# A change to a kernel

A Trainium2 kernel in Tile for eight cores. Each change is traced through the code before it is run; then its result is given, and at the end why.

## The inputs

From the reference program:

~~~python
D_MODEL = 1024
BATCH = 1
SEQ = 512
DEPTH = 1
CHUNK = 64
N_META = 16
LEAD_PAD = CHUNK - N_META
A_HEADS = 16
A_KV_HEADS = 4
A_GROUP = A_HEADS // A_KV_HEADS
A_HEAD_DIM = 64
WINDOW = 128
WINDOW_CHUNKS = WINDOW // CHUNK
G_HEADS = 8
G_DK = 128
G_DV = 128
CONV_K = 4
FFN_HIDDEN = -(-8 * D_MODEL // (3 * 256)) * 256
ALPHA = (2 * DEPTH) ** 0.25
BETA_INIT = (8 * DEPTH) ** -0.25
A_Q = A_HEADS * A_HEAD_DIM
A_KV = A_KV_HEADS * A_HEAD_DIM
G_QK = G_HEADS * G_DK
G_VW = G_HEADS * G_DV
SPLITS = (A_Q, A_KV, A_KV, G_QK, G_QK, G_VW, G_VW, G_HEADS, G_HEADS, D_MODEL, D_MODEL)
SPLIT_IDX = [int(i) for i in np.cumsum(SPLITS)[:-1]]
PROJ_WIDTH = int(sum(SPLITS))
CONV_CH = 2 * G_QK + G_VW
kernel_name = "hybrid_swa_sink_gdn_gated_merge_deepnorm"
_drawn_inputs = setup_float32
def setup_float32(seed: int = 0) -> dict:
    key = jax.random.key(0)
    ks = jax.random.split(key, 24)
    f32 = jnp.float32
    def nrm(k, shape, scale):
        return jax.random.normal(k, shape, f32) * scale
    dt = jnp.exp(jax.random.uniform(ks[9], (DEPTH, G_HEADS), f32, math.log(1e-3), math.log(1e-1)))
    return {
        'x': nrm(ks[0], (BATCH, SEQ, D_MODEL), 1.0),
        'meta': nrm(ks[1], (N_META, D_MODEL), 1.0),
        'ln_in_g': 1.0 + nrm(ks[2], (D_MODEL,), 0.02),
        'ln_in_b': nrm(ks[3], (D_MODEL,), 0.02),
        'w_in': nrm(ks[4], (DEPTH, D_MODEL, PROJ_WIDTH), D_MODEL ** -0.5),
        'b_in': nrm(ks[5], (DEPTH, PROJ_WIDTH), 0.02),
        'attn_sinks': nrm(ks[6], (DEPTH, A_HEADS), 1.0),
        'conv_w': nrm(ks[7], (DEPTH, CONV_K, CONV_CH), CONV_K ** -0.5),
        'a_log': jnp.log(jax.random.uniform(ks[8], (DEPTH, G_HEADS), f32, 1.0, 16.0)),
        'dt_bias': dt + jnp.log(-jnp.expm1(-dt)),
        'gdn_norm_g': 1.0 + nrm(ks[10], (DEPTH, G_DV), 0.02),
        'w_branch_a': nrm(ks[11], (DEPTH, A_Q, D_MODEL), BETA_INIT * A_Q ** -0.5),
        'w_branch_b': nrm(ks[12], (DEPTH, G_VW, D_MODEL), BETA_INIT * G_VW ** -0.5),
        'w_out': nrm(ks[13], (DEPTH, D_MODEL, D_MODEL), BETA_INIT * D_MODEL ** -0.5),
        'b_out': nrm(ks[14], (DEPTH, D_MODEL), 0.02),
        'ln1_g': 1.0 + nrm(ks[15], (DEPTH, D_MODEL), 0.02),
        'ln1_b': nrm(ks[16], (DEPTH, D_MODEL), 0.02),
        'w_ffn_in': nrm(ks[17], (DEPTH, D_MODEL, 2 * FFN_HIDDEN), D_MODEL ** -0.5),
        'w_ffn_out': nrm(ks[18], (DEPTH, FFN_HIDDEN, D_MODEL), BETA_INIT * FFN_HIDDEN ** -0.5),
        'ln2_g': 1.0 + nrm(ks[19], (DEPTH, D_MODEL), 0.02),
        'ln2_b': nrm(ks[20], (DEPTH, D_MODEL), 0.02),
    }
def setup_float32(seed=0):
    import zlib
    import numpy as np
    out = dict(_drawn_inputs(seed))
    spreads = {}
    factors = {'meta': 4.492,
     'ln_in_b': 2.799,
     'b_in': 8.0,
     'attn_sinks': 200.0,
     'gdn_norm_g': 27.684,
     'b_out': 3.285,
     'ln1_g': 2.746,
     'ln1_b': 2.758,
     'ln2_g': 22.744,
     'ln2_b': 23.696,
     'w_branch_a': 5.884}
    for name, (base, spread) in spreads.items():
        noise = np.random.default_rng([zlib.crc32(name.encode()), seed]).standard_normal(out[name].shape)
        drawn = base * np.exp(spread * noise) if base else spread * noise
        out[name] = __import__('jax').numpy.asarray(drawn.astype(out[name].dtype))
    for name, factor in factors.items():
        out[name] = (out[name] * factor).astype(out[name].dtype)
    return out
def setup_inputs():
    return {k: jnp.asarray(v).astype(jnp.bfloat16) for k, v in setup_float32(0).items()}
~~~

## The kernel

This version passes the check below. Parts that the changes do not touch are left out, as marked.

~~~python
from concourse import mybir
import concourse.bass as bass
BF = mybir.dt.bfloat16
F32 = mybir.dt.float32
AF = mybir.ActivationFunctionType
ALU = mybir.AluOpType
AX = mybir.AxisListType
GROUPS = [list(range(8))]
ALL = ("core_a", "core_b", "hbm")
ALPHA = 2.0 ** 0.25
NEG = -1.0e30
TAGS = {"w_k": ("w2k", 7), "w_v": ("w2k", 7), "w_q": ("w2k", 7), "w_aq": ("w2k", 7), "w_ga": ("w2k", 7), "w_gb": ("w2k", 7), "w_z": ("w2k", 7),
        "Y": ("Y", 4), "TT": ("TT", 4), "Tn": ("Tn", 2), "sg": ("sg", 2),
        "kTth": ("th", 2), "vTth": ("th", 2), "qTth": ("th", 2),
        "wakd": ("a2k", 3), "Qb": ("a2k", 3), "Pe": ("a2k", 3), "Pn": ("a2k", 3), "PT": ("a2k", 3),
        "tg": ("f2k", 2), "xc": ("f2k", 2), "y": ("f2k", 2),
        "w_branch_a": ("w16k", 1), "part": ("w16k", 1), "tmpA": ("t1", 2)}
def input_shard_spec():
    return {"w_ffn_out": (None, ALL, None), "x": (None, ALL, None), "meta": (ALL, None), "attn_sinks": (None, ALL),
            "dt_bias": (None, ALL), "a_log": (None, ALL)}
class Timed:
    LAT = {"PE": 0.2, "ACT": 0.15, "DVE": 0.15, "POOL": 0.15}
    def __init__(self, eng, name, clk, cur):
        self.eng, self.name, self.clk, self.cur = eng, name, clk, cur
    def cost(self, op, a, k):
        if op == "preload_act_table_set":
            return 1.28
        aps = [x for x in list(a) + list(k.values()) if hasattr(x, "free_size")]
        if not aps:
            return 0.0
        n = 1
        for d_ in aps[0].shape[1:]:
            n *= d_
        psum = any("PSUM" in str(x.space).upper() for x in aps)
        if self.name == "PE":
            return max(0.036, 0.00053 * n)
        if self.name == "ACT":
            cols = sum(hasattr(k.get(x), "free_size") for x in ("bias", "scale"))
            return 0.085 + 0.00072 * n + 0.093 * cols + (0.075 if "accum_out" in k else 0.0)
        if self.name == "DVE":
            if op == "tensor_reduce":
                n = 432
            return 0.065 + (0.00104 if psum else 0.00055) * n
        if ALU.pow in a:
            return 0.35 + 0.158 * n
        return 0.14 + 0.0019 * n
    def __getattr__(self, op):
        f = getattr(self.eng, op)
        def call(*a, **k):
            r = f(*a, **k)
            start = max(self.clk[self.name], self.cur["ready"])
            self.clk[self.name] = start + self.cost(op, a, k)
            self.cur["fin"] = max(self.cur["fin"], self.clk[self.name] + self.LAT[self.name])
            return r
        return call
def kernel(tc, ins, outs):
    nc = tc.nc
    pid = nc.partition_id()
    with tc.sbuf_pool(name="sb", bufs=1) as sb, tc.psum_pool(name="ps", bufs=8) as psm, tc.manual_schedule():
        build(tc, nc, pid, ins, outs[0], sb, psm)
def build(tc, nc, pid, ins, out, sb, psm):
    w_in, b_in = ins["w_in"], ins["b_in"]
    clk = {"PE": 0.0, "ACT": 0.0, "DVE": 0.0, "POOL": 0.0}
    cur = {"ready": 0.0, "fin": 0.0, "puts": [], "rels": []}
    V, S, G, PE, LD = Timed(nc.vector, "DVE", clk, cur), Timed(nc.scalar, "ACT", clk, cur), Timed(nc.gpsimd, "POOL", clk, cur), Timed(nc.tensor, "PE", clk, cur), nc.sync
    uid = [0]
    def T(shape, dt=BF, name="t"):
        uid[0] += 1
        if name in TAGS:
            tag, n_ = TAGS[name]
            return sb.tile(shape, dt, name=f"{name}_{uid[0]}", tag=tag, bufs=n_)
        return sb.tile(shape, dt, name=f"{name}_{uid[0]}")
    def P(dt=F32, name="p"):
        uid[0] += 1
        return psm.tile([128, 512 if dt == F32 else 1024], dt, name=f"{name}_{uid[0]}", tag="bank")
    def mm(o, l, r, start=True, stop=True, **kw):
        return PE.matmul(o, l, r, start=start, stop=stop, **kw)
    def after(inst, on):
        tc.add_manual_dep(inst.ins, on.ins.name, mybir.DependencyInfo(mybir.DependencyClass.Sync, mybir.DependencyReason.DATA), reason="hold")
    cps = lambda o_, i_: S.copy(o_, i_)
    cpv = lambda o_, i_: V.tensor_copy(o_, i_)
    hA, hB = T([128, 8, 264], name="hA"), T([128, 8, 264], name="hB")
    rya, rgt, ybr = T([128, 8, 64], name="rya"), T([128, 8, 128], name="rgt"), T([128, 8, 64], name="ybr")
# ... lines 84 to 101 left out
    with tc.collective(replica_groups=GROUPS, shared_outs=list(dsts.values()), sems=len(dsts)) as cc:
        sem = dict(zip(dsts, cc.sems))
        def send(key, src, **pat):
            inc = cc.remote_dma_broadcast_einops(dsts[key], src, remote_sem=sem[key], **pat)
            cc.wait_inc(sem[key], inc, acquire=[dsts[key]])
# ... lines 107 to 130 left out
        def wsrc(off, width):
            return w_in[0, :, bass.ds(off, width)].rearrange("(k p) c -> p k c", p=128)
        def wload(col0, name):
            t_ = T([128, 8, 128], name=name)
            return t_, LD.dma_start(out=t_[:], in_=wsrc(pid * 128 + col0, 128))
        wv2 = T([128, 8, 66], name="wv2")
        LD.dma_start(out=wv2[:, :, 0:64], in_=wsrc(kv * 64 + 1280, 64))
        for i_ in range(2):
            with nc.allow_non_contiguous_dma(reason="two columns"):
                LD.dma_start(out=wv2[:, :, 64 + i_:65 + i_], in_=wsrc(pid + 5632 + 8 * i_, 1))
            if i_ == 0:
                w_k, _ = wload(2560, "w_k")
# ... lines 143 to 159 left out
        def spin(n, w=512):
            for _ in range(n):
                mm(warm[:, 0:w], wz[:, 0:128], wz[:, 0:w])
        spin(6)
        pl = P(BF, "pl")
        PE.transpose(pl[:, 0:16], rl[:], ident[0:16, 0:16])
        spin(8, 128)
        st = T([66, 2, 6], F32, "st")
        for hf in range(2):
            V.bn_stats(st[:, hf, :], xa[:, hf * 512:(hf + 1) * 512])
        mv = T([66, 2], F32, "mv")
        V.bn_aggr(mv[:], st[:])
        lv = T([66, 2], F32, "lv")
        S.activation(lv[:, 1:2], mv[:, 1:2], AF.Abs_reciprocal_sqrt, bias=eps5[0:66, :])
        cl = T([128, 16], F32, "cl")
        V.tensor_copy(cl[:], pl[:, 0:16])
        xn = [T([66, 512], name="xn") for _ in range(2)]
        hs = [T([128, 4, 66], name="hs") for _ in range(2)]
        px = [P(BF, "px") for _ in range(4)]
        for k0, k1 in ((0, 2), (2, 4), (4, 8)):
            hf = k0 // 4
            V.tensor_scalar(xn[hf][:, k0 * 128 - hf * 512:k1 * 128 - hf * 512], xa[:, k0 * 128:k1 * 128], mv[:, 0:1], lv[:, 1:2], ALU.subtract, ALU.mult)
            for k in range(k0, k1):
                PE.transpose(px[2 * hf + k % 2][:, k % 4 // 2 * 66:(k % 4 // 2 + 1) * 66], xn[hf][:, k % 4 * 128:(k % 4 + 1) * 128], ident[0:66, 0:66])
        for k in range(8):
            hf = k // 4
            d_, s_ = hs[hf][:, k % 4, :], px[2 * hf + k % 2][:, k % 4 // 2 * 66:(k % 4 // 2 + 1) * 66]
            if k % 2:
                last_hs = S.activation(d_, s_, AF.Identity, bias=cl[:, 8 + k:9 + k], scale=cl[:, k:k + 1])
            else:
                V.tensor_scalar(d_, s_, cl[:, k:k + 1], cl[:, 8 + k:9 + k], ALU.mult, ALU.add)
        S.preload_act_table_set("natural_log_exp_and_others")
        for i in range(2):
            send(f"hA{i}", hs[0][:, 2 * i:2 * i + 2, :].rearrange("p k t -> p (k t)"), repeat="R p f -> S p R f")
        send("hB", hs[1][:].rearrange("p k t -> p (k t)"), repeat="R p f -> S p R f")
        hv = [h.rearrange("p r (k t) -> p k r t", t=66) for h in (hA2[0], hA2[1], hB[:])]
        def H(k):
            return hv[min(k // 2, 2)][:, k - 2 * min(k // 2, 2)]
        def hall(k):
            return H(k)[:, :, 0:64]
        def hmeta(k):
            return H(k)[:, :, 64:66]
        def htok(k, r_):
            return H(k)[:, r_, 0:64]
        hmr = T([128, 8, 128], name="hmr")
        def hmr_copy(kh):
            k0, n_ = ((0, 2), (2, 2), (4, 4))[kh]
            V.tensor_copy(hmr[:, k0:k0 + n_, :].rearrange("p k (c r m) -> p k c r m", c=8, m=2),
                          hv[kh][:, :, :, 64:66].unsqueeze(2).to_broadcast([128, n_, 8, 8, 2]))
        pr = P(BF, "pr")
        PE.transpose(pr[:, 0:16], ra[:], ident[0:16, 0:16])
        ca = T([128, 16], F32, "ca")
        V.tensor_copy(ca[:], pr[:, 0:16])
        psk = P(name="psk")
        mm(psk[:, 0:1], onesb[0:1, :], r1[:, 67:68])
        ea = T([128, 1], F32, "ea")
        S.activation(ea[:], psk[:, 0:1], AF.Exp)
        spin(13, 128)
        hmr_copy(0)
        hmr_copy(1)
        dg = T([128, 12, 128], BF, "dg")
        for jc in (1, 2, 0):
            if jc == 2:
                hmr_copy(2)
            for j in range(4):
                V.tensor_scalar(dg[:, j * 3 + jc, :], ident[:], ca[:, 4 + j * 3 + jc:5 + j * 3 + jc], None, ALU.mult)
        U = T([128, 128], BF, "U")
        G.affine_select(U[:], onesb[:], pattern=[[1, 128]], compare_op=ALU.is_ge, fill=0.0, base=0, channel_multiplier=-1)
        SL = T([128, 128], BF, "SL")
        G.affine_select(SL[:], onesb[:], pattern=[[-1, 128]], compare_op=ALU.is_gt, fill=0.0, base=0, channel_multiplier=1)
        NGs = T([128, 128], BF, "NGs")
        G.affine_select(NGs[:], zerob[:], pattern=[[-1, 128]], compare_op=ALU.is_gt, fill=-NEG, base=0, channel_multiplier=1)
        def blockdiag(b, name):
            t_ = T([128, 128], BF, name)
            n = 128 // b
            G.affine_select(t_[:].rearrange("p (a b) -> p a b", b=b), onesb[:].rearrange("p (a b) -> p a b", b=b),
                            pattern=[[-b, n], [0, b]], compare_op=ALU.is_ge, fill=0.0, base=0, channel_multiplier=1)
            G.affine_select(t_[:].rearrange("p (a b) -> p a b", b=b), t_[:].rearrange("p (a b) -> p a b", b=b),
                            pattern=[[b, n], [0, b]], compare_op=ALU.is_ge, fill=0.0, base=b - 1, channel_multiplier=-1)
            return t_
        bd = {b: blockdiag(b, f"bd{b}") for b in (8, 16, 32, 64)}
        bd[128] = onesb
        G.tensor_tensor(mtmp[:], mhalf2[:], mhalf[:], ALU.pow)
        w_v, d_wv = wload(3584, "w_v")
        after(d_wv, last_hs)
        w_q, _ = wload(1536, "w_q")
        w_aq, _ = wload(0, "w_aq")
        w_ak = T([128, 8, 64], name="w_ak")
        LD.dma_start(out=w_ak[:], in_=wsrc(kv * 64 + 1024, 64))
        LD.dma_start(out=rb[0:2, :], in_=b_in[0, 5648:5648 + 2048].rearrange("(k c) -> k c", c=1024)[:, bass.ds(pid * 128, 128)])
        LD.dma_start(out=rb[2:3, :], in_=b_in[0:1, bass.ds(pid * 128, 128)])
        LD.dma_start(out=rb[3:4, 0:64], in_=b_in[0:1, bass.ds(kv * 64 + 1024, 64)])
        LD.dma_start(out=rb[3:4, 64:128], in_=b_in[0:1, bass.ds(kv * 64 + 1024, 64)])
        LD.dma_start(out=rb[4:5, :], in_=ins["gdn_norm_g"][0:1, :])
        LD.dma_start(out=r1[:, 68:70], in_=ins["attn_sinks"][:, :])
        LD.dma_start(out=r1[:, 128:256], in_=b_in[0:1, bass.ds(pid * 128 + 4608, 128)])
        w_ga, _ = wload(5648, "w_ga")
        w_gb, _ = wload(6672, "w_gb")
        w_z, _ = wload(4608, "w_z")
        rw = T([1, 1024], name="rw")
        LD.dma_start(out=rw[:], in_=ins["b_out"][0:1, :])
        pieces = []
        def wfull(name):
            t_ = T([128, 8, 1024], name=name)
            for k in range(0, 8, 2):
                pieces.append(LD.dma_start(out=t_[:, k:k + 2, :], in_=ins[name][0, k * 128:(k + 2) * 128, :].rearrange("(k p) c -> p k c", p=128)))
            return t_
        Wa = wfull("w_branch_a")
        Wb = wfull("w_branch_b")
        Wo = wfull("w_out")
        wfg = T([128, 8, 352], name="wfg")
        wfu = T([128, 8, 352], name="wfu")
        for k in range(0, 8, 4):
            for w_, o_ in ((wfg, 0), (wfu, 2816)):
                pieces.append(LD.dma_start(out=w_[:, k:k + 4, :], in_=ins["w_ffn_in"][0, k * 128:(k + 4) * 128, bass.ds(pid * 352 + o_, 352)].rearrange("(k p) c -> p k c", p=128)))
        wfo = T([128, 3, 1024], name="wfo")
        pieces.append(LD.dma_start(out=wfo[:, 0:2, :], in_=ins["w_ffn_out"][0, 0:256, :].rearrange("(k p) c -> p k c", p=128)))
        pieces.append(LD.dma_start(out=wfo[0:96, 2, :], in_=ins["w_ffn_out"][0, 256:352, :]))
        for i in range(3, len(pieces)):
            after(pieces[i], pieces[i - 3])
        gb1 = T([128, 2, 512], name="gb1")
        gb2 = [T([128, 2, 256], name="gb2") for _ in range(2)]
        rows_ = []
        for i_, n_ in enumerate(("g", "b")):
            for hf in range(2):
                rows_.append(LD.dma_start(out=gb1[hf * 64:(hf + 1) * 64, i_, :], in_=ins["ln1_" + n_][0, hf * 512:(hf + 1) * 512].partition_broadcast(64)))
            for o_ in range(4):
                rows_.append(LD.dma_start(out=gb2[0][o_ * 32:(o_ + 1) * 32, i_, :], in_=ins["ln2_" + n_][0, o_ * 256:(o_ + 1) * 256].partition_broadcast(32)))
            rows_.append(LD.dma_start(out=gb2[1][0:64, i_, :], in_=ins["ln2_" + n_][0].rearrange("(o c) -> o c", c=256).unsqueeze(0).to_broadcast([16, 4, 256])))
        def half(k, s):
            return H(k)[:, 4 * s:4 * s + 4, :]
        pk2 = [P(name="pk") for _ in range(2)]
        def proj_k_part(s, ks):
            for k in ks:
                mm(pk2[s][:, 0:264], w_k[:, k, :], half(k, s), start=(k == 0), stop=(k == 7))
        pav = P(name="pav")
        pavv = pav[:, 0:330].rearrange("p (t c) -> p t c", c=66)
        mm(pavv, onesb[0:1, :], r1[:, 0:66].unsqueeze(1).to_broadcast([1, 5, 66]), stop=False)
        mm(pavv[:, :, 65:66], onesb[0:1, :], r1[:, 66:67].unsqueeze(1).to_broadcast([1, 5, 1]), start=False, stop=False)
        for k0, k1 in ((0, 2), (2, 4), (4, 8)):
            if k0 < 4:
                for s in range(2):
                    proj_k_part(s, range(k0, k1))
            for t in range(5):
                for k in range(k0, k1):
                    if t < 4:
                        for u in range(2):
                            mm(pavv[u * 64:(u + 1) * 64, t, :], htok(k, 2 * t + u), wv2[:, k, :], start=False, stop=False)
                    else:
                        mm(pavv[:, t, :], hmr[:, k, :], wv2[:, k, :], start=False, stop=(k == 7))
        sh, sh_t, threads = {}, {}, []
        for e_ in clk:
            clk[e_] = 0.0
        free = [0.0] * 5
        KEEP = {"m": 0, "f": 1, "d": 2}
        PEN = {0: 0.0, 1: 0.05, 2: 0.1, 3: 0.15, 4: 0.2}
        due = {}
        def spawn(gen, prio, indep=False):
            th_ = dict(gen=gen, prio=prio, indep=indep, ready=cur["fin"], name=gen.__name__)
            r_ = next(gen)
            th_["eng"], th_["cond"] = (r_, None) if isinstance(r_, str) else r_
            threads.append(th_)
        def put(k_, v_=True):
            sh[k_] = v_
            cur["puts"].append(k_)
        def rel(b_, n=1):
            cur["rels"] += [b_] * n
        def B(b_, name, dt=F32):
            free.sort()
            free.pop(0)
            return P(dt, name)
        def got(*keys, bank=None, n=1):
            def cond():
                if any(k_ not in sh_t for k_ in keys):
                    return None
                c_ = max([sh_t[k_] for k_ in keys] + [0.0])
                if bank is not None:
                    if len(free) < n + KEEP[bank]:
                        return None
                    c_ = max(c_, sorted(free)[n - 1])
                return c_
            return cond
        def run():
            while threads:
                best = None
                for th_ in threads:
                    c_ = th_["cond"]() if th_["cond"] else 0.0
                    if c_ is None:
                        continue
                    rd = max(th_["ready"], c_)
                    at = min(clk["ACT"], clk["DVE"]) if th_["eng"] == "ANY" else clk[th_["eng"]]
                    late = th_["indep"] and at >= due.get(th_["name"], 99.0)
                    key = max(rd, at) + (-0.02 if late else PEN[th_["prio"]])
                    if best is None or key < best[0]:
                        best = (key, rd, th_)
                assert best is not None, [(t_["gen"].__name__, t_["eng"]) for t_ in threads]
                _, rd, th_ = best
                gap = rd - clk["PE"]
                if th_["eng"] == "PE" and gap > 0.4 and len(free) > 3 and sorted(free)[0] <= clk["PE"]:
                    cur.update(ready=clk["PE"], fin=0.0)
                    idle = B("d", "idle")
                    for _ in range(int((gap - 0.2) / 0.07)):
                        mm(idle[:, 0:128], wz[:, 0:128], wz[:, 0:128])
                    free.append(clk["PE"] + 0.1)
                cur.update(ready=rd, fin=rd, puts=[], rels=[])
                r_ = next(th_["gen"], None)
                for k_ in cur["puts"]:
                    sh_t[k_] = cur["fin"]
                for b_ in cur["rels"]:
                    free.append(cur["fin"])
                th_["ready"] = 0.0 if th_["indep"] else cur["fin"]
                if r_ is None:
                    threads.remove(th_)
                else:
                    th_["eng"], th_["cond"] = (r_, None) if isinstance(r_, str) else r_
        def on_act():
            return max(clk["ACT"], cur["ready"]) <= max(clk["DVE"], cur["ready"])
        def cpa(o_, i_):
            (cps if on_act() else cpv)(o_, i_)
        def bc4(c_):
            return c_.unsqueeze(2).to_broadcast([128, 4, 128])
        def r4(p_):
            return p_[:, 0:512].rearrange("p (t c) -> p t c", t=4)
        def tl(a, t):
            return a[:, 16 + t * 128:16 + (t + 1) * 128]
        def evac_half(n_, s, ps, bcol, on_act):
            src = ps[:, 0:264].rearrange("p (r t) -> p r t", t=66)
            d_ = bufs[n_][:, 19 + 256 * s:19 + 256 * (s + 1)].rearrange("p (r t) -> p r t", t=64)
            m_ = bufs[n_][:, 3 + 8 * s:11 + 8 * s].rearrange("p (r t) -> p r t", t=2)
            if on_act:
                S.activation(d_, src[:, :, 0:64], AF.Identity, bias=bcol)
                S.activation(m_, src[:, :, 64:66], AF.Identity, bias=bcol)
            else:
                V.tensor_scalar(d_, src[:, :, 0:64], bcol, None, ALU.add)
                V.tensor_scalar(m_, src[:, :, 64:66], bcol, None, ALU.add)
        def proj_k():
            for s in range(2):
                yield "PE"
                proj_k_part(s, range(4, 8))
                put(f"k{s}", pk2[s])
        def conv_silu(n_, jc, out_, b_, prio):
            th = T([128, 528], name=out_ + "th")
            o_ = T([128, 528], name=out_)
            fin_ = cur["fin"]
            for s in range(2):
                spawn(conv_half(n_, jc, out_, b_, s, th, o_), prio)
                threads[-1]["ready"] = fin_
            sh[out_ + "_"] = o_
            yield "DVE", got(out_ + "0", out_ + "1")
            put(out_, o_)
        def conv_half(n_, jc, out_, b_, s, th, o_):
            c_ = slice(264 * s, 264 * s + 264)
            yield "PE", got(bank=b_)
            p_ = B("f", "pc")
            for j in range(4):
                mm(p_[:, 0:264], dg[:, j * 3 + jc, :], bufs[n_][:, 264 * s + j:264 * s + j + 264], start=(j == 0), stop=(j == 3))
            yield "ACT", got("tbl")
            S.activation(th[:, c_], p_[:, 0:264], AF.Tanh, scale=0.5)
            yield "DVE"
            V.scalar_tensor_tensor(o_[:, c_], th[:, c_], 1.0, p_[:, 0:264], ALU.add, ALU.mult)
            rel("f")
            put(f"{out_}{s}")
        def gbcast(mask, p_):
            for t in range(4):
                sl = slice(t * 128, (t + 1) * 128)
                for i in range(2):
                    mm(p_[:, sl], lah[:, i, t:t + 1].to_broadcast([128, 128]), U[:], start=(i == 0), stop=False)
                mm(p_[:, sl], ident[:], mask[:], start=False)
        sm = T([128, 16, 5], F32, "sm")
        xa_, la, beta = sm[:, 4, :], sm[:, 9, :], sm[:, 3, :]
        cN, cV, cKb = sm[:, 10, :], sm[:, 11, :], sm[:, 12, :]
        lah = T([128, 2, 5], BF, "lah")
        gcol = T([128, 2, 5], F32, "gcol")
        eg = T([128, 3, 5], F32, "eg")
        Dm = T([128, 4, 128], BF, "Dm")
        DmT = T([128, 4, 128], BF, "DmT")
        Dmm = T([16, 16], BF, "Dmm")
        Vw = T([128, 2, 4, 64], name="Vw")
        Vmr = T([128, 64], name="Vmr")
        def decay():
            yield "DVE"
            V.tensor_copy(xa_, pavv[:, :, 65])
            V.scalar_tensor_tensor(sm[:, 5, :], xa_, -1.0, xa_, ALU.mult, ALU.max)
            V.tensor_scalar(sm[:, 0, :], pavv[:, :, 64], -1.0, 80.0, ALU.mult, ALU.min)
            yield "ACT"
            S.activation(sm[:, 6, :], sm[:, 5, :], AF.Exp, scale=-1.0)
            S.activation(sm[:, 7, :], sm[:, 6, :], AF.Ln, bias=1.0)
            S.activation(sm[:, 1, :], sm[:, 0, :], AF.Exp)
            S.preload_act_table_set("exp_and_others")
            put("tbl")
            spawn(windows(), 2)
            threads[-1]["ready"] = clk["ACT"]
            cur["fin"] = clk["ACT"] - 1.28 + 0.15
            yield "DVE"
            V.scalar_tensor_tensor(sm[:, 8, :], xa_, 0.0, sm[:, 7, :], ALU.max, ALU.add)
            V.tensor_scalar(la, sm[:, 8, :], ea[:], -1.0, ALU.mult, ALU.mult)
            V.tensor_copy(lah[:, 0, :], la)
# ... lines 457 to 466 left out
            for i in range(2):
                mm(pg[0:16, 16:32], lah[0:16, i, 4:5].to_broadcast([16, 16]), U[0:16, 0:16], start=(i == 0), stop=False)
            mm(pg[0:16, 16:32], ident[0:16, 0:16], NGs[0:16, 0:16], start=False)
            yield "DVE"
            V.tensor_copy(gcol[:, 0, :], pgv[:, 0, :])
# ... lines 472 to 491 left out
        def decay_T():
            yield "PE", got("Dm1", bank="f")
            pET = B("f", "pET", BF)
            for t in range(4):
                PE.transpose(pET[:, t * 128:(t + 1) * 128], Dm[:, t, :], ident[:])
            yield "DVE"
            V.tensor_tensor(DmT[:], r4(pET), ident[:].unsqueeze(1).to_broadcast([128, 4, 128]), ALU.add)
            rel("f")
            put("DmT")
        Vmm = T([128, 8, 64], name="Vmm")
        def windows():
            yield "ACT", got("tbl")
            S.copy(Vw[:, 0, :, :], pavv[:, 0:4, 0:64])
            S.copy(Vmr[:], pavv[:, 4, 0:64])
            rel("f")
            yield "POOL", got("offs")
# ... lines 508 to 515 left out
        def keys_k():
# ... lines 517 to 549 left out
            NM = T([16, 1, 16], name="NM")
# ... lines 551 to 556 left out
        def k_norm(ve):
            yield "POOL"
            r = T([128, 5], F32, "r")
            G.tensor_tensor(r[:], ve[:], mhalf[:, 0:5], ALU.pow)
            put("r")
            yield "DVE"
            V.scalar_tensor_tensor(cV, beta, 0.5, r[:], ALU.mult, ALU.mult)
            put("cV")
        VK = T([128, 4, 256], name="VK")
# ... lines 566 to 602 left out
        AT = T([128, 4, 128], name="AT")
# ... lines 604 to 637 left out
        def dense():
            for n_, w, t_ in (("v", w_v, 5.0), ("q", w_q, 11.0)):
                for s in range(2):
# ... lines 641 to 643 left out
                    for k in range(8):
                        if k % 2 == 0 and k:
                            due["dense"] = t_ + (s * 8 + k) * 0.25
                            yield "PE"
# ... lines 648 to 650 left out
        def dense_full(names, who="dense_full"):
            for n_, w, t_ in names:
                due[who] = t_
                yield "PE", got("wakd" if n_ == "ak" else "cb", bank="d")
                p_ = B("d", "p" + n_)
                for k in range(8):
                    if k:
                        due[who] = t_ + k * 0.5
                        yield "PE"
                    mm(p_[:], w[:, k, :], hall(k), start=(k == 0), stop=(k == 7))
                put(n_, p_)
        cb = T([128, 5], F32, "cb")
# ... lines 663 to 668 left out
        def pool_early():
            yield "POOL"
            for b in (8, 16, 32, 64):
                offm[b] = T([128, 128], BF, f"off{b}")
                G.tensor_tensor(offm[b][:], bd[2 * b][:], bd[b][:], ALU.subtract)
            put("offs")
            yield "POOL"
            G.tensor_copy(wakd[:].rearrange("p k (r c) -> p k r c", r=2), w_ak[:].unsqueeze(2).to_broadcast([128, 8, 2, 64]))
            put("wakd")
            yield "POOL"
            G.memset(Qb[:].rearrange("p a b c -> p (a b c)"), 0.0)
            put("Qb0")
        def scale_row():
            yield "POOL", got("Vw")
            G.tensor_scalar(rw[:], rw[:], 1.0 / ALPHA, None, ALU.mult)
            put("rwscaled")
# ... lines 685 to 697 left out
        def meta_keys():
            yield "PE", got("wakd", "cb", bank="f")
            pakm = B("f", "pakm")
            for k in range(8):
                mm(pakm[:, 0:16], wakd[:, k, :], hmeta(k), start=(k == 0), stop=(k == 7))
            mm(pakm[:, 16:18], onesb[0:1, :], r1[:, 68:70])
            yield "DVE"
            V.tensor_scalar(akT[:, 0:16], pakm[:, 0:16], cb[:, 3:4], None, ALU.add)
            for hh in range(2):
                V.tensor_copy(snk[hh * 64:(hh + 1) * 64, :], pakm[hh * 64:(hh + 1) * 64, 16 + hh:17 + hh])
            rel("f")
            put("akm")
# ... lines 710 to 735 left out
        def attention():
# ... lines 737 to 763 left out
            yield "DVE"
            cpv(PT[:, 0:4, :].rearrange("p a b -> p (a b)"), ppt[0][:, 0:512])
            cps(PT[:, 4:8, :].rearrange("p a b -> p (a b)"), ppt[1][:, 0:512])
            cpv(PmT[:], ppt[0][:, 512:640])
            rel("f", 2)
            yield "PE", got("Vw", bank="f")
            pya = B("f", "pya")
            for c in range(8):
                for hh in range(2):
                    o_ = pya[hh * 64:(hh + 1) * 64, c * 64:(c + 1) * 64]
                    mm(o_, Vw[:, 1 - c % 2, c // 2, :], PT[:, c, hh * 64:(hh + 1) * 64], stop=False)
                    mm(o_, Vmm[:, c, :], PmT[:, hh * 64:(hh + 1) * 64], start=False)
            yield "ACT"
            S.copy(sya[:], pya[:].rearrange("p (s c) -> p s c", c=64))
# ... lines 778 to 814 left out
        def residual(e_):
            yield "PE", got("rwscaled", "ybn1" if e_ else "mq0", bank="f")
            pmx[e_] = B("f", "pmx")
            for hf in range(2):
                rr_ = slice(hf * 64, (hf + 1) * 64)
                mm(pmx[e_][rr_, 0:256], onesb[0:1, 0:64], rw[:, hf * 512 + e_ * 256:hf * 512 + (e_ + 1) * 256], stop=False)
                for j in range(2):
                    mm(pmx[e_][rr_, j * 128:(j + 1) * 128], hs[hf][:, 2 * e_ + j, 0:64], ident[:], start=False, stop=False)
        def gate_z():
            yield "ACT", got("z", "cb", "tbl")
            pz = sh["z"]
            tz, zb, zs = (T([128, 512], name=x) for x in ("tz", "zb", "zs"))
            S.activation(tz[:], pz[:], AF.Tanh, bias=hb[:, 3:4], scale=0.5)
            yield "DVE"
            V.tensor_scalar(zb[:], pz[:], hb[:, 4:5], hb[:, 5:6], ALU.mult, ALU.add)
            rel("d")
            yield "DVE"
            V.scalar_tensor_tensor(zs[:], tz[:], 1.0, zb[:], ALU.add, ALU.mult)
            put("zs", zs)
        def gates():
            for gi, n_ in enumerate(("ga", "gb")):
                yield "ACT", got(n_, "cb", "tbl")
                tg = T([128, 512], F32, "tg")
                S.activation(tg[:], sh[n_][:], AF.Tanh, bias=hb[:, gi:gi + 1], scale=0.5)
                rel("d")
                yield "DVE"
                V.tensor_scalar(sgt[:, :, gi, :], tg[:].rearrange("p (s c) -> p s c", c=64), 0.5 / ALPHA, 0.5 / ALPHA, ALU.mult, ALU.add)
            send("rgt", sgt[:].rearrange("p s a c -> p s (a c)"), rearrange="R p S f -> S p R f")
            cur["fin"] += 1.2
            put("rgt")
        offm = {}
        def off_blocks(key, R, n, NT):
            b = 8
            while b < R:
                yield "POOL", got("offs")
                o_ = T([R, n, R], name=f"offT{b}")
                G.tensor_tensor(o_[:], NT[:], offm[b][0:R, 0:R].unsqueeze(1).to_broadcast([R, n, R]), ALU.mult)
                put(f"off{key}_{b}", o_)
                b *= 2
        def inverse(key, R, n, Nn, lead):
            I_ = ident[0:R, 0:R]
            W_ = n * R
            cp0, cp1 = (cpv, cps) if lead else (cps, cpv)
            e0 = "DVE"
            def bc(m_):
                return m_[0:R, 0:R].unsqueeze(1).to_broadcast([R, n, R])
            def v3(p_):
                return p_[0:R, 0:W_].rearrange("p (n c) -> p n c", n=n)
            def cols():
                return [(i, slice(i * R, (i + 1) * R)) for i in range(n)]
            def two():
                return B("m", "pi"), B("m", "pi")
# ... lines 867 to 875 left out
            V.tensor_tensor(A1T[:], P1T[:], bc(ident), ALU.add)
            cps(NT[:], v3(pt_))
            rel("m")
            spawn(off_blocks(key, R, n, NT), 1)
# ... lines 880 to 891 left out
            for i, c in cols():
                mm(pa[0:R, c], P2T[:, i, :], P2[:, i, :])
                mm(pb[0:R, c], I_, A1T[:, i, :], stop=False)
                mm(pb[0:R, c], P2[:, i, :], A1T[:, i, :], start=False)
            yield e0
            Y, TT = T([R, n, R], name="Y"), T([R, n, R], name="TT")
            V.tensor_tensor(Y[:], v3(pa), bc(ident), ALU.add)
            cps(TT[:], v3(pb))
            rel("m", 2)
            b = 8
            while True:
# ... lines 903 to 912 left out
                if not last:
# ... lines 914 to 917 left out
                    TT = TT2
# ... lines 919 to 928 left out
                Y = T([R, n, R], name="Y")
# ... lines 930 to 936 left out
        def tile_ops(t):
# ... lines 938 to 947 left out
            if t < 3:
                mm(p2[:, 0:128], uw[t][:, 128:256], Kd[:, t, :])
            mm(p2[:, 128:256], qn[:, t, :], ident[:], stop=False)
            mm(p2[:, 128:256], uw[t][:, 128:256], AT[:, t, :], start=False)
            yield "ANY"
            mq = mq_[t] = T([128, 256], name="mq")
# ... lines 954 to 957 left out
        def scan():
# ... lines 959 to 972 left out
            for t in range(4):
                yield "PE", got(f"uw{t}", f"mq{t}", bank="m", n=2 if t < 3 else 1)
                if t < 3:
                    pS = B("m", "pS")
                    mm(pS[:, 0:128], Kd[:, t, :], uw[t][:, 0:128], stop=False)
                    mm(pS[:, 0:128], mq_[t][:, 0:128], St[:], start=False)
                po = pos[t] = B("m", "po")
                mm(po[:, 0:128], AT[:, t, :], uw[t][:, 0:128], stop=False)
                mm(po[:, 0:128], mq_[t][:, 128:256], St[:], start=False)
                spawn(outputs(t), 1 if t < 3 else 0)
                threads[-1]["ready"] = cur["fin"]
# ... lines 984 to 1057 left out
        for t in range(4):
            spawn(tile_ops(t), 0)
        spawn(merge_yb(), 0)
        spawn(branches(), 1)
        for e_ in range(2):
            spawn(residual(e_), 3)
        run()
        S.preload_act_table_set("abs_reciprocal_sqrt_and_small")
        for e_, ks in ((0, range(4)), (1, range(4)), (0, range(4, 6)), (0, range(6, 8)), (1, range(4, 8))):
            for k in ks:
                for hf in range(2):
                    mm(pmx[e_][hf * 64:(hf + 1) * 64, 0:256], mg[:, k, :], Wo[:, k, hf * 512 + e_ * 256:hf * 512 + (e_ + 1) * 256], start=False, stop=(k == 7))
        warm = P(name="warm2")
        xn1 = T([128, 512], BF, "xn1")
        e1 = T([128, 2, 2], F32, "e1")
        for e_ in range(2):
            S.activation(xn1[:, e_ * 256:(e_ + 1) * 256], pmx[e_][:, 0:256], AF.Square, accum_out=e1[:, e_, 1:2])
            V.tensor_reduce(e1[:, e_, 0:1], pmx[e_][:, 0:256], axis=AX.X, op=ALU.add)
        ms1 = P(name="pm1")
        spin(4, 128)
        for e_ in range(2):
            mm(ms1[:, 0:2], pair2[:], e1[:, e_, :], start=(e_ == 0), stop=(e_ == 1))
        rr1 = T([128, 3], F32, "rr1")
        V.tensor_scalar(rr1[:, 0:1], ms1[:, 0:1], ms1[:, 0:1], ms1[:, 1:2], ALU.mult, ALU.subtract)
        S.activation(rr1[:, 2:3], rr1[:, 0:1], AF.Abs_reciprocal_sqrt, bias=epsa[:], scale=-1.0)
        S.preload_act_table_set("silu_and_others")
        xc = [T([128, 256], F32, "xc") for _ in range(2)]
        for e_ in range(2):
            V.scalar_tensor_tensor(xc[e_][:], pmx[e_][:, 0:256], ms1[:, 0:1], gb1[:, 0, e_ * 256:(e_ + 1) * 256], ALU.subtract, ALU.mult)
        spin(16, 128)
        ph = [P(BF, "ph") for _ in range(2)]
        h1s = [T([128, 8, 32], name="h1s") for _ in range(2)]
        for e_ in range(2):
            V.scalar_tensor_tensor(xn1[:, e_ * 256:(e_ + 1) * 256], xc[e_][:], rr1[:, 2:3], gb1[:, 1, e_ * 256:(e_ + 1) * 256], ALU.mult, ALU.add)
            for j in range(2):
                PE.transpose(ph[e_][:, j * 128:(j + 1) * 128], xn1[:, (2 * e_ + j) * 128:(2 * e_ + j + 1) * 128], ident[:])
        def kk(k):
            return ((k % 4) // 2) * 4 + (k // 4) * 2 + k % 2
        for g in range(2):
            for e_ in range(2):
                src = ph[e_][:, 0:256].rearrange("p (j h t) -> p h j t", j=2, h=2)[:, :, :, g * 32:(g + 1) * 32]
                V.tensor_copy(h1s[g][:, 4 * e_:4 * e_ + 4, :].rearrange("p (h j) t -> p h j t", h=2), src)
                if g == 0:
                    send(f"h10{e_}", h1s[0][:, 4 * e_:4 * e_ + 4, :].rearrange("p k t -> p (k t)"), repeat="R p f -> S p R f")
        send("h11", h1s[1][:].rearrange("p k t -> p (k t)"), repeat="R p f -> S p R f")
        spin(20, 128)
        V.tensor_reduce(am4[:], ident[0:64, 0:64].rearrange("p (t q) -> p t q", q=4), axis=AX.X, op=ALU.max)
        V.tensor_scalar(pairq[:].rearrange("p (t q) -> p t q", q=4), am4[:].unsqueeze(2).to_broadcast([64, 16, 4]), 1.0 / 1024, None, ALU.mult)
        G.memset(selq[:].rearrange("p q f -> p (q f)"), 0.0)
        for q in range(4):
            G.tensor_copy(selq[:, q, :].rearrange("p (t q) -> p t q", q=4)[:, :, q], amod[:])
        h1q = T([128, 2, 2, 64], name="h1q")
        for i in range(2):
            for j in range(2):
                for e_ in range(2):
                    G.tensor_copy(h1q[:, i, j].rearrange("p (t h e) -> p e h t", h=2, e=2)[:, e_],
                                  h1s[1][:].rearrange("p (e h j) t -> p e j h t", h=2, j=2)[:, e_, j, :, i * 16:(i + 1) * 16])
        wfx = T([128, 8, 128], name="wfx")
        act = [T([128, 3, 256], name="act") for _ in range(2)]
        part_ = T([128, 2, 2, 1024], name="part")
        part = [part_[:, g] for g in range(2)]
        h1v = {}
        for k in range(8):
            h1v[0, k] = flat[0][:, (kk(k) // 4) * 1024:(kk(k) // 4 + 1) * 1024].rearrange("p (r k i a) -> p k i r a", r=8, k=4, i=2)[:, kk(k) % 4]
            h1v[1, k] = flat[1].rearrange("p (r k i a) -> p k i r a", r=8, k=8, i=2)[:, kk(k)]
        order = sorted(range(8), key=kk)
        G.tensor_copy(wfx[:, :, 0:96], wfg[:, :, 256:352])
        G.tensor_copy(wfx[:, :, 96:128], wfu[:, :, 320:352])
        def ffn_in(g, f, mid=None, between=None):
            fs = slice(f * 128, f * 128 + 128)
            pgg, puu = P(name="pgg"), P(name="puu")
            for n_, k in enumerate(order):
                mm(pgg[:, 0:256], wfg[:, k, fs], h1v[g, k], start=(n_ == 0), stop=(n_ == 7))
            sg = T([128, 256], F32, "sg")
            S.activation(sg[:], pgg[:, 0:256], AF.Silu)
            for n_, k in enumerate(order):
                if n_ == 2 and mid is not None:
                    mid()
                mm(puu[:, 0:256], wfu[:, k, fs], h1v[g, k], start=(n_ == 0), stop=(n_ == 7))
            if between is not None:
                between()
            V.tensor_tensor(act[g][:, f, :], puu[:, 0:256], sg[:], ALU.mult)
        def ffn_in_rest():
            pgg = [P(name="pgg") for _ in range(2)]
            sg = [T([128, 256], F32, "sg") for _ in range(2)]
            for g in range(2):
                for n_, k in enumerate(order):
                    mm(pgg[g][:, 0:256], wfx[:, k, :], h1v[g, k], start=(n_ == 0), stop=(n_ == 7))
                S.activation(sg[g][0:96, :], pgg[g][0:96, 0:256], AF.Silu)
                V.tensor_tensor(act[g][64:96, 2, :], pgg[g][96:128, 0:256], sg[g][64:96, :], ALU.mult)
            puu = P(name="puu")
            for n_, k in enumerate(order):
                for g in range(2):
                    mm(puu[g * 64:(g + 1) * 64, 0:256], wfu[:, k, 256:320], h1v[g, k], start=(n_ == 0), stop=(n_ == 7))
            for g in range(2):
                V.tensor_tensor(act[g][0:64, 2, :], puu[g * 64:(g + 1) * 64, 0:256], sg[g][0:64, :], ALU.mult)
        def out_mm(p_, g, i, f, cs, start, stop):
            R = 128 if f < 2 else 96
            mm(p_[:, 0:cs.stop - cs.start], act[g][0:R, f, i * 128:(i + 1) * 128], wfo[0:R, f, cs], start=start, stop=stop)
        def evac(e_, d_, s_):
            if e_ == "D":
                V.tensor_scalar(d_, s_, 1.0 / ALPHA, None, ALU.mult)
            else:
                S.activation(d_, s_, AF.Copy, scale=1.0 / ALPHA)
        def halves():
            return [(P(name="pf"), slice(hf * 512, (hf + 1) * 512)) for hf in range(2)]
        def out_first(g, i, fs):
            ps = halves()
            for p_, cs in ps:
                for n_, f in enumerate(fs):
                    out_mm(p_, g, i, f, cs, n_ == 0, False)
            return ps
        def out_last(g, i, f, ps, engines):
            for (p_, cs), e_ in zip(ps, engines):
                out_mm(p_, g, i, f, cs, False, True)
                evac(e_, part[g][:, i, cs], p_[:])
        def res_a():
            pfin = P(name="pfin")
            for q in range(4):
                qs = slice(q * 32, (q + 1) * 32)
                for j in range(2):
                    mm(pfin[qs, j * 128:(j + 1) * 128], h1s[0][:, kk(2 * q + j), :], ident[:], start=(j == 0), stop=False, tile_position=(0, q * 32))
            return pfin
        def sum_a(pfin):
            for i in range(2):
                for q in range(4):
                    mm(pfin[q * 32:(q + 1) * 32, 0:256], sel[:, i, :], prc[0][:, i, q * 256:(q + 1) * 256], start=False, stop=(i == 1), tile_position=(0, q * 32))
        def res_b(i):
            pfin = P(name="pfin")
            for j in range(2):
                mm(pfin[0:64, j * 128:(j + 1) * 128], h1q[:, i, j], ident[:], start=(j == 0), stop=False)
            return pfin
        def sum_b(i, pfin, qs):
            for q in qs:
                mm(pfin[0:64, 0:256], selq[:, q, :], prc[1][:, i, q * 256:(q + 1) * 256], start=False, stop=(q == 3))
        def norm(key, pfin, R, pairm, on_act):
            src = pfin[0:R, 0:256]
# ... lines 1195 to 1218 left out
        for i in range(2):
            out_last(0, i, 2, out_first(0, i, (0, 1)), "AD")
            send(f"pr0{i}", part[0][:, i], rearrange="R (S a) c -> S (R a) c")
        ffn_in(1, 0)
        pa_ = res_a()
        na = norm("fi0", pa_, 128, pair4, False)
        sum_a(pa_)
        next(na)
# ... lines 1227 to 1229 left out
        out_last(1, 0, 1, ps1, "AA")
        send("pr10", part[1][:, 0], rearrange="R (S a) c -> S (R a) c")
        quarters = [slice(0, 512), slice(512, 768), slice(768, 1024)]
        for cs, e_ in zip(quarters, "DDA"):
            p_ = P(name="pf")
            for f in (0, 2, 1):
                out_mm(p_, 1, 1, f, cs, f == 0, f == 1)
            evac(e_, part[1][:, 1, cs], p_[:, 0:cs.stop - cs.start])
            if cs.start != 512:
                hf = cs.start // 512
                send(f"pr11{hf}", part[1][:, 1, hf * 512:(hf + 1) * 512], rearrange="R (S a) c -> S (R a) c")
        S.preload_act_table_set("abs_reciprocal_sqrt_and_small")
        pb_ = [res_b(i) for i in range(2)]
# ... lines 1243 to 1262 left out
~~~

## The check

Each version is built for the chip and then run in the instruction-level simulator with its race detector on. The run must end, and the outputs must be finite and agree with the reference within bounds. A version can fail by a data race, a semaphore race, a deadlock, NaN or inf, wrong values, a read of memory that it has not written, or a refusal by the build. The simulator fills memory that was never written with NaN and refuses most reads of bytes that still belong to an earlier tile. Tile gives a tile its slot at its first write; tiles of one tag take their slots in the order in which the code first writes them, while other ready work may be reordered; a deadlock over slots is found when the kernel is built. The race detector takes semaphore waits and drains, with what follows from them, as order. Queue order serves between TensorE's matmuls and transposes, except in the row-tile case below; on another engine it does not order a compute instruction's write after an earlier compute instruction's read, whatever the distance. It also counts as data races, when nothing orders them, two engines on one PSUM bank and 32-partition quadrant, reads included; two matmuls from different row tiles of one tiling mode into one bank and quadrant; and two Pool instructions in which different Q7 cores both read or both write the same 16 partitions, the cores being counted from each operand's start partition. A wait on an engine's compute instruction covers its earlier compute instructions. Most reads of SBUF or PSUM bytes last written under another tensor's name are refused, padding included.

## Change 1, to the kernel above

~~~diff
--- before.py
+++ after.py
@@ -303,8 +303,7 @@
             for t in range(5):
                 for k in range(k0, k1):
                     if t < 4:
-                        for u in range(2):
-                            mm(pavv[u * 64:(u + 1) * 64, t, :], htok(k, 2 * t + u), wv2[:, k, :], start=False, stop=False)
+                        mm(pavv[:, t, :], H(k)[:, 2 * t:2 * t + 2, 0:64], wv2[:, k, :], start=False, stop=False)
                     else:
                         mm(pavv[:, t, :], hmr[:, k, :], wv2[:, k, :], start=False, stop=(k == 7))
         sh, sh_t, threads = {}, {}, []
~~~

### Trace

1. Inventory. The single hunk lies in the loop `for k0, k1 in ((0, 2), (2, 4), (4, 8))`, branch `t < 4`. Two matmuls, with stationary `htok(k, 2 * t + u)` and output `pavv[u * 64:(u + 1) * 64, t, :]`, become one with stationary `H(k)[:, 2 * t:2 * t + 2, 0:64]` and output `pavv[:, t, :]`. It touches the `pav` bank, received buffers `hA2[0]`, `hA2[1]`, `hB`, and weights `wv2`. No tag, semaphore, tile or DMA changes.

2. Shapes. `hv` rearranges to `p k r t` with t=66, so `H(k)` is [128, 8, 66]. The slice is [128, 2, 64], which is 128 stationary columns. Moving `wv2[:, k, :]` is [128, 66], and `pavv[:, t, :]` is [128, 66]. Contraction is 128 and M is 128, within the array.

3. Are tokens placed on the same output partitions? Trip k=0, t=0: columns 0-63 are r=0 and 64-127 are r=1; formerly u=0 filled partitions 0-63 from r=0 and u=1 filled 64-127 from r=1. Middle k=3, t=2: `min(3 // 2, 2)` = 1, index 3-2=1 in `hA2[1]`, rows 4 and 5. Last k=7, t=3: `hB`, index 7-4=3, rows 6 and 7. Flattening puts row 2t+u, token j, at u*64+j each time. The placement matches.

4. Is the slice legal as stationary? Dim 0 still supplies all 128 partitions. The later dims are element steps: the r stride, then a unit step over 64, both inside the partition's row. The Trainium skill's SBUF page describes an operand as one start address with step and count pairs, and says only that dim 0 picks partitions. In `hB` the r stride is 4*66 = 264 elements, well under the 16-bit step. Multi-dim moving operands already occur in `half(k, s)`, but no printed stationary operand has two separate free dims; `wakd` and `hmr` are materialised copies. That precedent gap leaves a risk rather than a rule broken.

5. Fast weight load now becomes eligible, with 128 bf16 columns. The Trainium skill gives its column step range; the innermost step is 1. Chunks of 32 never straddle the break at column 64, as 64 is a multiple of 32. The skill does not say that two free dims are refused.

6. Accumulation bits. The first `mm(pavv, onesb[0:1, :], ..., stop=False)` has the default `start=True` and writes 128 partitions by 330 columns, so all four quadrants have the bits set on those columns. Each new matmul has `start=False` and adds over 66 of them. For t=0, k=0 to 7 gives eight additions per element, as before. The final `stop=(k == 7)` on t=4 stays, and the Trainium skill's PSUM page says `last_mm` has no observable effect. Sums are unchanged.

7. Bank conflicts? Old pairs used column tiles at 0 and 64 with full K; new ones span all columns with full K. No different row tiles appear: K=128 throughout, except the bias matmuls with K=1, which precede them and are unchanged. Every writer in this loop is TensorE; the readers (among them `V.tensor_copy(xa_, pavv[:, :, 65])` and `S.copy(Vw...)`) use the same tile, whose accesses Tile tracks.

8. Are the received bytes ready? The union of rows 2t and 2t+1 is exactly what the pair read, in the same buffers under the same names, with `send` giving `acquire=[dsts[key]]`. No wait went with the removed lines. Column 64:66 (meta) remains excluded by `0:64`.

9. Does the host-side scheduler move? `Timed.cost` charges max(0.036, 0.00053*66) = 0.036 per matmul. There were 4*8*2 = 64 matmuls and there are now 32, so the PE clock falls by about 1.15 before `clk[e_] = 0.0`. `cur["fin"]` is set to 0.0 before the first `spawn`, so no smaller value is carried into it. Emission stays gated by `got(...)`, which requires the keys and free banks `n + KEEP[bank]`, and dependencies are tracked by Tile. The thread bodies of `attention`, `decay`, `scan` and others are partly left out; no printed order is forced wrong.

10. Weighing. Values, bits, readiness and bank ownership all hold. The riskiest new access is the two-dim stationary `H(k)[:, 2 * t:2 * t + 2, 0:64]`; its width of 128 and its row order close the value question, leaving a possible build refusal as the runner-up. The forecast is that the version passes.

Verdict before the run: it passes the check (chance of passing: 71 in 100).

### Result

The version was refused by the build.

~~~text
AssertionError: matmul: the stationary operand (lhsT) lowers to [[2112, 128], [132, 2], [1, 64]], which must be a [K, M] pattern with exactly one free dimension (got 3 dims including the partition dim); slice or rearrange lhsT so its free dims merge (the compiler back end: "RHS AP can only have one free dimension")
~~~

## Trying a fix

The build says that a stationary operand must have exactly one free dimension. The new `H(k)[:, 2 * t:2 * t + 2, 0:64]` has two: `[2112, 128]` is the partition dim, then `[132, 2]` steps from row 2t to row 2t+1, then `[1, 64]` walks the tokens. A row of `hA2` is 2*66 = 132 elements, so 64 tokens end before the next row starts and the dims cannot merge; in `hB` the row step is 4*66 = 264. The old `htok` took one row. Step 4 saw this gap but called it only a risk. A repair that keeps the merged matmul has to supply the 128 stationary columns per `t` and `k` as one free dimension. Returning to two matmuls would undo the change, so the tokens are packed first. Two-k tiles of 2 KiB fit the existing `f2k` slots.

~~~diff
--- before.py
+++ after.py
@@ -14,5 +14,5 @@
         "kTth": ("th", 2), "vTth": ("th", 2), "qTth": ("th", 2),
         "wakd": ("a2k", 3), "Qb": ("a2k", 3), "Pe": ("a2k", 3), "Pn": ("a2k", 3), "PT": ("a2k", 3),
-        "tg": ("f2k", 2), "xc": ("f2k", 2), "y": ("f2k", 2),
+        "htk": ("f2k", 2), "tg": ("f2k", 2), "xc": ("f2k", 2), "y": ("f2k", 2),
         "w_branch_a": ("w16k", 1), "part": ("w16k", 1), "tmpA": ("t1", 2)}
 def input_shard_spec():
@@ -301,8 +301,13 @@
                 for s in range(2):
                     proj_k_part(s, range(k0, k1))
+            htk = {}
+            for kp in range(k0, k1, 2):
+                htk[kp // 2] = T([128, 2, 512], name="htk")
+                for k in range(kp, kp + 2):
+                    nc.vector.tensor_copy(htk[kp // 2][:, k - kp, :].rearrange("p (r t) -> p r t", t=64), hall(k))
             for t in range(5):
                 for k in range(k0, k1):
                     if t < 4:
-                        mm(pavv[:, t, :], H(k)[:, 2 * t:2 * t + 2, 0:64], wv2[:, k, :], start=False, stop=False)
+                        mm(pavv[:, t, :], htk[k // 2][:, k % 2, t * 128:(t + 1) * 128], wv2[:, k, :], start=False, stop=False)
                     else:
                         mm(pavv[:, t, :], hmr[:, k, :], wv2[:, k, :], start=False, stop=(k == 7))
~~~

Each stationary slice is now 128 adjacent elements, with row 2t+u, token j at column u*64+j, so values and output partitions stay. Four `htk` tiles pass through two slots; the last two follow the emitted reads of the first two, so no wait cycle forms, and no SBUF is added. The copies leave the planner's clocks alone. What remains is left-out uses of `f2k`; they look a small risk. Chance of passing: 80 in 100.

The patched version passed the check.

The pass confirms that the packed `htk` slices are accepted and keep the values, and that the two `f2k` slots bring no race or deadlock; it was not run on a chip. The patch cures the fault for the check and keeps the merged matmul. It gives up an overlap: the copies follow `hmr_copy(2)` on VectorE, so even the token matmuls for k below 4 now wait for `hB`.

## Why change 1 failed

The rule that decides the case comes from the message: the stationary operand must be a [K, M] pattern with exactly one free dimension. Before the change, `htok(k, r_)` fixed the row and kept only its 64 tokens, so each stationary slice was one contiguous run.

On a chip. The build refuses this version, so no program exists and nothing reaches a chip.

The trace in hindsight. Step 4 went wrong. It saw that "no printed stationary operand has two separate free dims; `wakd` and `hmr` are materialised copies", then closed the gap as "a risk rather than a rule broken". It rested legality on the general step and count pairs, without checking whether a matmul's stationary side is narrower.

Step 5 is also unsound, though its chunks of 32 indeed do not straddle the break. It took the break at column 64 as harmless because chunks are 32 wide. The range that it cites is for one column step, from which the distance between chunks follows. With step 1 the chunks begin at 0, 32, 64 and 96, while this operand's begin at 0, 32, 132 and 164 in `hA2[0]`, and at 0, 32, 264 and 296 in `hB`. That single step was a sign of one free dimension.

Step 9's 1.15 recounts correctly. Step 10 named a build refusal as the runner-up, but on the strength of steps 4 and 5 it forecast a pass. The patched version keeps the row order that step 3 worked out and packs the tokens into it.

To carry over. When two matmuls are merged by widening the stationary slice, write the lowered lhsT pattern and check that its free dims merge into one; a gap, such as runs of 64 columns that start 132 apart, prevents it.
